# A change to a kernel

A Trainium2 kernel in Tile. Each change is traced through the code before it is run; then its result is given, and at the end why.

## The inputs

From the reference program:

~~~python
D_MODEL = 1024
BATCH = 1
SEQ = 512
DEPTH = 2
CHUNK = 64
N_META = 16
N_HEADS_A = 8
HEAD_DIM = 64
D_A = N_HEADS_A * HEAD_DIM
N_IDX_HEADS = 8
IDX_DIM = HEAD_DIM
TOPK_MAX = 256
POOL_WINDOWS = (2, 4, 8, 16)
N_POOL_GROUPS = len(POOL_WINDOWS)
D_B = D_MODEL // 2
POOL_GROUP_DIM = D_B // N_POOL_GROUPS
Q_BLOCK = 128
ROPE_THETA = 10000.0
EPS = 1e-6
NEG_INF = -1e30
IN_WIDTHS = (D_A, HEAD_DIM, HEAD_DIM, D_A, D_B, D_B, N_IDX_HEADS * IDX_DIM, IDX_DIM, N_IDX_HEADS, 2 * D_MODEL)
D_IN = sum(IN_WIDTHS)
kernel_name = 'hybrid_dsa_pool_gated_block'
_drawn_inputs = setup_inputs
def setup_inputs(seed: int = 0) -> dict:
    key = jax.random.key(seed)
    ks = jax.random.split(key, 12)
    def nrm(k, shape, scale):
        return scale * jax.random.normal(k, shape, jnp.float32)
    return {
        'x': nrm(ks[0], (BATCH, SEQ, D_MODEL), 1.0),
        'meta_tokens': nrm(ks[1], (N_META, D_MODEL), 1.0),
        'norm_gain': 1.0 + nrm(ks[2], (DEPTH, D_MODEL), 0.05),
        'w_in': nrm(ks[3], (DEPTH, D_MODEL, D_IN), D_MODEL ** -0.5),
        'q_norm_gain': 1.0 + nrm(ks[4], (DEPTH, HEAD_DIM), 0.05),
        'k_norm_gain': 1.0 + nrm(ks[5], (DEPTH, HEAD_DIM), 0.05),
        'pool_w': nrm(ks[6], (DEPTH, N_POOL_GROUPS, POOL_GROUP_DIM, POOL_GROUP_DIM), POOL_GROUP_DIM ** -0.5),
        'pool_b': nrm(ks[7], (DEPTH, D_B), 0.02),
        'pool_scale': 1.0 + nrm(ks[8], (DEPTH, D_B), 0.1),
        'w_branch_a': nrm(ks[9], (DEPTH, D_A, D_MODEL), D_A ** -0.5),
        'w_branch_b': nrm(ks[10], (DEPTH, D_B, D_MODEL), D_B ** -0.5),
        'w_out': nrm(ks[11], (DEPTH, D_MODEL, D_MODEL), D_MODEL ** -0.5),
    }
def setup_inputs(seed=0):
    import zlib
    import numpy as np
    out = dict(_drawn_inputs(seed))
    spreads = {}
    factors = {'q_norm_gain': 8.0, 'k_norm_gain': 8.0, 'pool_b': 6.016}
    for name, (base, spread) in spreads.items():
        noise = np.random.default_rng([zlib.crc32(name.encode()), seed]).standard_normal(out[name].shape)
        drawn = base * np.exp(spread * noise) if base else spread * noise
        out[name] = jnp.asarray(drawn.astype(out[name].dtype))
    for name, factor in factors.items():
        out[name] = (out[name] * factor).astype(out[name].dtype)
    return out
~~~

## The kernel

This version passes the check below. Parts that the changes do not touch are left out, as marked.

~~~python
from collections import deque
from contextlib import ExitStack
import concourse.bass as bass
import concourse.tile as tile
from concourse import mybir
from concourse._compat import with_exitstack
F32 = mybir.dt.float32
F32R = mybir.dt.float32r
# ... lines 9 to 15 stand in the diff
NM = 16
NH = 8
HD = 64
EPS = 1e-6
BIG = 1e30
TAKEN = -3e38
# ... lines 22 to 51 stand in the diff
        chunks += [[(w_rows(w_a[l], c, 512), 0)] for c in (0, 512)]
        chunks += [[(w_rows(w_out[l], c, 256), 0)] for c in (0, 256, 512, 768)]
    W = {"load": 0, "prep": 0, "use": 0}
# ... lines 55 to 69 left out
    def w_prep_enqueue():
# ... lines 71 to 79 left out
        def step(s):
            r = raws[c][s]
            a, b = s * kt // 2, (s + 1) * kt // 2
            act.copy(hi[:, a:b], r)
            dve.tensor_sub(lo[:, a:b], r, f(hi[:, a:b]))
            if s == 1:
                del raws[c]
# ... lines 87 to 95 stand in the diff
        w_prep_enqueue()
        return w
    pend = deque()
    fill = deque()
    count = [0]
    rate = [1]
    def later(fn, n=2):
        pend.append((count[0] + n, fn))
    def pump(n=1):
        for _ in range(n):
            while fill:
                try:
                    next(fill[0])
# ... lines 109 to 116 stand in the diff
        for p in due:
# ... lines 118 to 169 stand in the diff
        gk = tmp.tile([128, 64], F32, tag="gk", name="gk", bufs=1)
        gp.tensor_scalar(gk, gains[:, 1, l], -0.125, None, op0=OP.mult)
        gq = gains[:, 0, l]
        def bc(g):
            return g[:, None, :].to_broadcast([128, 5, 64])
# ... lines 175 to 186 stand in the diff
    HT = {}
    def norm_half(l, hf, rstd):
        a, n = (0, HB) if hf == 0 else (HB, T - HB)
        rb = bank("a")
        for t in ((0, 1, 2) if hf == 0 else (3, 4)):
            s, m = TOK[t]
            pe.transpose(rb[:, s - a:s - a + m], rstd[:m, t:t + 1].to_broadcast([m, 128]), ident[:m, :m])
        hi = one.tile([128, KT, n], F32R, tag=f"h{hf}hi", name=f"h{hf}hi")
        lo = one.tile([128, KT, n], F32R, tag=f"h{hf}lo", name=f"h{hf}lo")
        HT[hf] = (hi, lo)
        for k in range(KT):
            t = tmp.tile([128, HB], F32, tag="tt", name="t", bufs=6)
            dve.scalar_tensor_tensor(t[:, :n], res[:, k, a:a + n], parT[:, l * 8 + k:l * 8 + k + 1], rb[:, :n],
                                     op0=OP.mult, op1=OP.mult)
            act.copy(hi[:, k], t[:, :n])
            (gp if k % 2 else dve).tensor_sub(lo[:, k], t[:, :n], f(hi[:, k]))
    def tok_group(t, w):
        s, m = TOK[t]
        hf = 0 if t <= 2 else 1
        o = s - hf * HB
        hi, lo = HT[hf]
        ps = bank("d")
        for k in range(KT):
            for j, (h, ww) in enumerate(((hi, w[0]), (hi, w[1]), (lo, w[0]))):
                pe.matmul(ps[:m, :256], h[:, k, o:o + m], ww[:, k, :], start=k == 0 and j == 0,
                          stop=k == KT - 1 and j == 2)
        return ps
    def dense(w, mt_, hf, o, n, rhs, kt=KT):
        ps = bank("d")
        hi, lo = rhs
        wh, wl = w
        for k in range(kt):
            lh, ll = wh[:, k, mt_ * 128:(mt_ + 1) * 128], wl[:, k, mt_ * 128:(mt_ + 1) * 128]
            for j, (a, b) in enumerate(((lh, hi), (lh, lo), (ll, hi))):
                pe.matmul(ps[:, :n], a, b[:, k, o:o + n], start=k == 0 and j == 0, stop=k == kt - 1 and j == 2)
        return ps
    def swapped(ap, h):
        return ap.rearrange("p (h a d) -> p h a d", h=h, a=2)[:, :, ::-1, :]
    def kv_post(l, t, ps):
        s, m = TOK[t]
        p2 = ps[:m, :256].rearrange("p (g c) -> p g c", g=2)[:, :, 0:64]
        sq = tmp.tile([128, 64], F32, tag="tt", name="sq", bufs=6)
        ss = small(1, "ss")
        act.activation(sq[:m], ps[:m, 0:64], AF.Square, accum_out=ss[:m])
        rk = small(1, "rk")
        inv_rms(rk[:m], ss[:m], HD)
# ... lines 233 to 261 stand in the diff
        t1 = tmp.tile([128, HB], F32, tag="tt", name="t1", bufs=6)
        t2 = tmp.tile([128, HB], F32, tag="tt", name="t2", bufs=6)
        v1 = t1[:m, :256].rearrange("p (h d) -> p h d", h=4)
        if normed:
            sq = tmp.tile([128, HB], F32, tag="tt", name="sq", bufs=6)
            act.activation(sq[:m, :256], ps[:m, :256], AF.Square)
            ss = small(4, "ss4")
            dve.tensor_reduce(ss[:m], sq[:m, :256].rearrange("p (h d) -> p h d", h=4), axis=AX.X, op=OP.add)
            rq = small(4, "rq")
# ... lines 271 to 277 stand in the diff
        gp.tensor_tensor(t1[:m, :256], t1[:m, :256], t2[:m, :256], op=OP.add)
        if normed:
            dve.tensor_tensor(v1, v1, rq[:m, :, None].to_broadcast([m, 4, 64]), op=OP.mult)
        qs = tmp.tile([128, 4, 128], F32R, tag="P", name="qs", bufs=3)
# ... lines 282 to 302 stand in the diff
                SC[i] = tmp.tile([128, n], F32, tag=f"sc{i}", name=f"sc{i}", bufs=1)
                dve.tensor_scalar(SC[i], r[:, :n], wsg[:, i, 0:1], 0.0, op0=OP.mult, op1=OP.add)
            else:
                dve.scalar_tensor_tensor(SC[i], r[:, :n], wsg[:, i, h:h + 1], SC[i], op0=OP.mult, op1=OP.add)
            yield
        if g == 1:
            dve.memset(SC[i][0:64, n - 64:n], -BIG)
    def topk_steps(tiles):
        for rnd in range(16):
# ... lines 312 to 321 stand in the diff
            dve.tensor_scalar(SC[i], SC[i], TAKEN, BIG, op0=OP.not_equal, op1=OP.mult)
            if i == 0:
                dve.memset(SC[0][0:64, n - 64:n], BIG)
# ... lines 325 to 416 stand in the diff
            tp = bank("d" if k % 2 else "a")
            for t in ts_:
                s, m = TOK[t]
# ... lines 420 to 454 stand in the diff
                    dst = qm[:, 4 * g:4 * g + 4, :]
                else:
# ... lines 457 to 468 stand in the diff
            for mi in range(2):
                j = 2 * c + mi
                for hf, a, n, o in halves:
                    ps = dense(w, mi, hf, o, n, HT[hf])
                    th = tmp.tile([128, HB], F32, tag="tt", name="th", bufs=6)
# ... lines 474 to 479 stand in the diff
        mlo = one.tile([128, 4, T], F32R, tag="Alo", name="mlo")
        def mix(j, u, pj, l=l, pw=pw, sb=sb, mhi=mhi, mlo=mlo, halves=halves):
            for hf, a, n, o in halves:
                ps = bank("a")
                pe.matmul(ps[:, :n], pw[:, j, :], pj[:, 16 + a:16 + a + n], start=True, stop=True)
                b = parT[:, 16 + 4 * l + j:17 + 4 * l + j]
                s = psc[:, 4 * l + j:4 * l + j + 1]
                d = sb[:, j, a:a + n]
                dve.scalar_tensor_tensor(d, ps[:, :n], b, d, op0=OP.add, op1=OP.mult)
# ... lines 489 to 499 stand in the diff
                    act.copy(u[:, 16 + a:16 + a + n], ps[:, :n])
                    group_done()
                cur, spare = u, None
# ... lines 503 to 509 stand in the diff
                wnd = float(2 << j)
# ... lines 511 to 517 stand in the diff
            for mi in range(2):
                j = j0 + mi
                if dst is None:
                    ta[j] = tmp.tile([128, T], F32, tag="B", name="ta", bufs=9)
                for hf, a, n, o in halves:
                    ps = dense(w, mi, hf, o, n, HT[hf])
# ... lines 524 to 548 stand in the diff
            w = chunk()
            for mi in range(4):
                j = 4 * c + mi
                for hf, a, n, o in halves:
                    ps = dense(w, mi, hf, a, n, (mhi, mlo), kt=4)
                    d = zb[:, j, a:a + n]
# ... lines 555 to 569 stand in the diff
            Z[hf] = (one.tile([128, KT, nn], F32R, tag=f"h{hf}hi", name=f"z{hf}hi"),
                     one.tile([128, KT, nn], F32R, tag=f"h{hf}lo", name=f"z{hf}lo"))
        for c in range(2):
            w = chunk()
            for mi in range(4):
                j = 4 * c + mi
                for hf, a, n, o in halves:
                    ps = dense(w, mi, hf, a, n, (ahi, alo), kt=4)
                    d = ta[j][:, a:a + n]
                    dve.scalar_tensor_tensor(d, d, 1.0, ps[:, :n], op0=OP.add, op1=OP.mult)
                    dve.tensor_add(d, d, zb[:, j, a:a + n])
                    act.copy(Z[hf][0][:, j, o:o + n], d)
# ... lines 582 to 608 stand in the diff
                    pe.matmul(sp[:m, t:t + 1], sq[:, s:s + m], ones, start=True, stop=True)
# ... lines 610 to 616 stand in the diff
                for t in range(1, 5):
                    s, m = TOK[t]
                    hf = 0 if t <= 2 else 1
                    o = s - hf * HB
                    tp = bank("a")
                    for b in range(2):
                        pe.transpose(tp[:, b * 128:(b + 1) * 128], res[:, 2 * c + b, s:s + 128], ident)
                    rt = tmp.tile([128, HB], F32, tag="tt", name="rt", bufs=6)
                    act.copy(rt[:, :256], tp[:, :256])
                    hi, lo = Z[hf]
                    ps = bank("d")
                    for k in range(KT):
                        for jj, (h, ww) in enumerate(((hi, w[0]), (hi, w[1]), (lo, w[0]))):
                            pe.matmul(ps[:, :256], h[:, k, o:o + m], ww[:, k, :], start=k == 0 and jj == 0,
                                      stop=k == KT - 1 and jj == 2)
                    ot = tmp.tile([128, HB], F32, tag="tt", name="ot", bufs=6)
# ... lines 633 to 640 stand in the diff
    0x3dcccccd, 0x3d99940d, 0x3d6655c2, 0x3d2cba15, 0x3d0186e3, 0x3cc2434f, 0x3c91ad39, 0x3c5a7bf2,
    0x3c23d70a, 0x3bf5b9b0, 0x3bb8449c, 0x3b8a2e77, 0x3b4f3e38, 0x3b1b690d, 0x3ae91528, 0x3aaec98e,
    0x3a83126f, 0x3a44948c, 0x3a136a16, 0x39dd1725, 0x39a5cb60, 0x3978a815, 0x393a7753, 0x390bd472]
def _tables():
    import numpy as np
    inv = np.array(_INV_FREQ, np.uint32).view(np.float32)
    ang = (np.arange(T, dtype=np.float32)[:, None] * inv[None, :]).astype(np.float64)
# ... lines 648 to 661 stand in the diff
    import concourse.bacc as bacc
# ... lines 663 to 669 stand in the diff
    args.append(nc.dram_tensor("out_0_dram", _OUT, F32, kind="ExternalOutput").ap())
    with tile.TileContext(nc) as tc:
        tile_block(tc, *args)
    r = run_bass_kernel_spmd(nc, [arrays], core_ids=[0])
    return r.results[0]["out_0_dram"]
~~~

## The check

Each version is built for the chip and then run in the instruction-level simulator with its race detector on. The run must end, and the outputs must be finite and agree with the reference within bounds. A version can fail by a data race, a semaphore race, a deadlock, NaN or inf, wrong values, a read of memory that it has not written, or a refusal by the build. The simulator fills memory that was never written with NaN and refuses most reads of bytes that still belong to an earlier tile. Tile gives a tile its slot at its first write; tiles of one tag take their slots in the order in which the code first writes them, while other ready work may be reordered; a deadlock over slots is found when the kernel is built.

## Change 1, to the kernel above

~~~diff
--- before.py
+++ after.py
@@ -9,7 +9,8 @@
 AF = mybir.ActivationFunctionType
 OP = mybir.AluOpType
 AX = mybir.AxisListType
-MANUAL = True
+def mark(label):
+    pass
 D = 1024
 KT = D // 128
 T = 528
@@ -22,30 +23,35 @@
 IDX_SCALE = (NH ** -0.5) * (HD ** -0.5)
 TOK = [(0, 16), (16, 128), (144, 128), (272, 128), (400, 128)]
 HB = 272
+NCOL = 968
+LB = 6
+LAG = 2
+R_TOPK = 1.25
+S_TOPK = 2
+R_ATT = 1.05
 NK = [144, 272, 400, 528]
 KPARTS = [[(0, 272)], [(0, 272)], [(0, 400)], [(0, 272), (272, 256)]]
 @with_exitstack
-def tile_block(ctx: ExitStack, tc: tile.TileContext, x, meta, norm_g, w_in, qn_g, kn_g, pool_w, pool_b, pool_s,
-               w_a, w_b, w_out, c_tab, out):
+def tile_block(ctx: ExitStack, tc: tile.TileContext, x, meta, w_in, pool_w, w_a, w_b, w_out, rows, hgain, c_tab, out):
     nc = tc.nc
     pe, act, dve, gp = nc.tensor, nc.scalar, nc.vector, nc.gpsimd
     one = ctx.enter_context(tc.tile_pool(name="one", bufs=1))
     wpool = ctx.enter_context(tc.tile_pool(name="wpool", bufs=2))
     tmp = ctx.enter_context(tc.tile_pool(name="tmp", bufs=2))
     psum = ctx.enter_context(tc.tile_pool(name="psum", bufs=4, space=bass.MemoryType.PSUM))
-    if MANUAL:
-        ctx.enter_context(tc.manual_schedule())
+    ctx.enter_context(tc.manual_schedule(engines={mybir.EngineType.PE}))
     def f(ap):
         return ap.bitcast(F32)
-    def bank(tag):
-        return psum.tile([128, 512], F32, tag=tag, name=tag)
+    BANKS = {"d": 3, "a": 4, "v": 1}
+    def bank(tag, dt=F32):
+        return psum.tile([128, 512], dt, tag=tag, name=tag, bufs=BANKS[tag])
     def w_rows(w, c0, cols):
         return w.rearrange("(k p) e -> p k e", p=128)[:, :, c0:c0 + cols]
     chunks = []
     for l in range(2):
         wi = w_rows(w_in[l], 0, w_in.shape[2])
         chunks.append([(wi[:, :, 512:640], 0), (wi[:, :, 2688:2816], 128)])
-        order = [2176, 2432, 0, 256, 1664, 1920, 1152, 1408, 3784, 640, 896, 4040, 4296, 4552]
+        order = [2176, 2432, 1664, 1920, 1408, 1152, 0, 640, 896, 256, 3784, 4040, 4296, 4552]
         chunks += [[(wi[:, :, c:c + 256], 0)] for c in order]
         chunks += [[(w_rows(w_b[l], c, 512), 0)] for c in (0, 512)]
         chunks += [[(wi[:, :, c:c + 256], 0)] for c in (2760, 3016, 3272, 3528)]
@@ -87,9 +93,11 @@
                 w_load()
         prep_q.append(lambda: step(0))
         prep_q.append(lambda: step(1))
-    def chunk():
+    def flush_prep():
         while prep_q:
             prep_q.popleft()()
+    def chunk():
+        flush_prep()
         c = W["use"]
         W["use"] += 1
         w = ready.pop(c)
@@ -109,8 +117,17 @@
                     break
                 except StopIteration:
                     fill.popleft()
+    credit = [0.0]
+    anchors = deque()
+    def last_dve():
+        for ins in reversed(nc.cur_bb.bb.instructions):
+            if ins.engine == mybir.EngineType.DVE:
+                return ins
     def group_done():
         count[0] += 1
+        anchors.append(last_dve())
+        if len(anchors) > LAG + 1:
+            anchors.popleft()
         if prep_q:
             prep_q.popleft()()
         due = [p for p in pend if p[0] <= count[0]]
@@ -118,52 +135,61 @@
             pend.remove(p)
         for p in due:
             p[1]()
-        pump(rate[0])
+        credit[0] += rate[0]
+        n = int(credit[0])
+        credit[0] -= n
+        pump(n)
     def flush():
         while pend:
             pend.popleft()[1]()
     def drain():
         while fill:
             pump()
-    consts = one.tile([128, 832], F32, name="consts")
+    warm = one.tile([128, 1], F32, name="warm")
+    ones = one.tile([128, 1], F32, name="ones")
+    dve.memset(ones, 1.0)
+    act.activation(warm, ones, AF.Exp)
+    consts = one.tile([128, NCOL], F32, name="consts")
     par = one.tile([32, 128], F32, name="par")
     gains = one.tile([128, 2, 2, 64], F32, name="gains")
     xt = one.tile([128, 4, D], F32, tag="C", name="xt")
     mt = one.tile([16, D], F32, tag="Alo", name="mt")
-    nc.scalar.dma_start(mt, meta)
-    for t in range(2):
-        nc.scalar.dma_start(xt[:, t, :], x[0, t * 128:(t + 1) * 128, :])
-    nc.sync.dma_start(consts[:, :128], c_tab[:, :128])
+    dma = nc.sync.dma_start
+    dma(consts[:, :328], c_tab[:, :328])
+    dma(mt, meta)
+    dma(xt[:, 0, :], x[0, 0:128, :])
+    dma(par, rows)
+    dma(xt[:, 1, :], x[0, 128:256, :])
     w_load()
     for t in range(2, 4):
-        nc.scalar.dma_start(xt[:, t, :], x[0, t * 128:(t + 1) * 128, :])
-    gp.dma_start(par[0:16], norm_g.rearrange("l (k p) -> (l k) p", p=128))
-    gp.dma_start(par[16:24], pool_b.rearrange("l (k p) -> (l k) p", p=128))
-    gp.dma_start(par[24:32], pool_s.rearrange("l (k p) -> (l k) p", p=128))
-    gp.dma_start(consts[:, 128:], c_tab[:, 128:])
-    gp.dma_start(gains[:, 0], bass.AP(tensor=qn_g.tensor, offset=qn_g.offset, ap=[[0, 128], [64, 2], [1, 64]]))
-    gp.dma_start(gains[:, 1], bass.AP(tensor=kn_g.tensor, offset=kn_g.offset, ap=[[0, 128], [64, 2], [1, 64]]))
+        dma(xt[:, t, :], x[0, t * 128:(t + 1) * 128, :])
+    dma(consts[:, 328:], c_tab[:, 328:])
+    dma(gains, bass.AP(tensor=hgain.tensor, offset=hgain.offset, ap=[[0, 128], [128, 2], [64, 2], [1, 64]]))
     w_load()
     ident = consts[:, 0:128]
-    ctab = consts[:, 128:448].rearrange("p (t d) -> p t d", t=5)
-    stab = consts[:, 448:768].rearrange("p (t d) -> p t d", t=5)
-    rect = consts[:, 768:832].rearrange("p (g c) -> p g c", g=4)
-    ones = one.tile([128, 1], F32, name="ones")
-    dve.memset(ones, 1.0)
+    rect = consts[:, 128:192].rearrange("p (g c) -> p g c", g=4)
+    repl = consts[:16, 192:320]
+    hmask = consts[:, 320:328]
+    ctab = consts[:, 328:648].rearrange("p (t d) -> p t d", t=5)
+    stab = consts[:, 648:968].rearrange("p (t d) -> p t d", t=5)
+    identr = one.tile([128, 128], F32R, name="identr")
+    act.copy(identr, ident)
     mhalf = one.tile([128, 1], F32, name="mhalf")
     dve.memset(mhalf, -0.5)
     parT = one.tile([128, 32], F32, name="parT")
     psc = one.tile([128, 8], F32, name="psc")
     res = one.tile([128, KT, T], F32, name="res")
-    KK = one.tile([128, 4, T], F32R, name="KK")
+    KK = one.tile([128, 2, T], F32R, name="KK")
+    KI = {}
     V = one.tile([128, 4, 64], F32, name="V")
     VM = one.tile([16, 64], F32, name="VM")
     wab = one.tile([128, 4, NH], F32, name="wab")
     wsg = one.tile([128, 4, NH], F32, name="wsg")
     Cq = one.tile([128, 5, 64], F32, name="Cq")
     Sq = one.tile([128, 5, 64], F32, name="Sq")
-    CK = one.tile([128, 5, 2, 64], F32, name="CK")
-    SK = one.tile([128, 5, 2, 64], F32, name="SK")
+    Ck = one.tile([128, 5, 64], F32, name="Ck")
+    Sk = one.tile([128, 5, 64], F32, name="Sk")
+    BV = one.tile([128, 4, 2, 64], F32, name="BV")
     def small(n, name):
         return tmp.tile([128, n], F32, tag=f"sm{n}", name=name, bufs=6)
     def tables(l):
@@ -175,12 +201,9 @@
         def sw(g):
             return g.rearrange("p (a d) -> p a d", a=2)[:, None, ::-1, :].to_broadcast([128, 5, 2, 32])
         s4 = stab.rearrange("p t (a d) -> p t a d", a=2)
-        gp.tensor_tensor(CK[:, :, 0, :], ctab, bc(gk), op=OP.mult)
-        gp.tensor_tensor(SK[:, :, 0, :].rearrange("p t (a d) -> p t a d", a=2), s4, sw(gk), op=OP.mult)
-        gp.tensor_copy(CK[:, :, 1, :], ctab)
-        gp.tensor_copy(SK[:, :, 1, :], stab)
-        gp.tensor_tensor(Cq, ctab, bc(gq), op=OP.mult)
-        gp.tensor_tensor(Sq.rearrange("p t (a d) -> p t a d", a=2), s4, sw(gq), op=OP.mult)
+        for tab, g, w in ((Ck, gk, Sk), (Cq, gq, Sq)):
+            gp.tensor_tensor(tab, ctab, bc(g), op=OP.mult)
+            gp.tensor_tensor(w.rearrange("p t (a d) -> p t a d", a=2), s4, sw(g), op=OP.mult)
     def inv_rms(o, i, n):
         gp.tensor_scalar(o, i, 1.0 / n, EPS, op0=OP.mult, op1=OP.add)
         gp.tensor_tensor(o, o, mhalf[:o.shape[0], :1].to_broadcast(list(o.shape)), op=OP.pow)
@@ -233,29 +256,38 @@
         t1 = tmp.tile([128, HB], F32, tag="tt", name="t1", bufs=6)
         t2 = tmp.tile([128, HB], F32, tag="tt", name="t2", bufs=6)
         v1 = t1[:m, :128].rearrange("p (g d) -> p g d", g=2)
-        dve.tensor_tensor(v1, p2, CK[:m, t], op=OP.mult)
-        dve.tensor_tensor(t2[:m, :128].rearrange("p (g a d) -> p g a d", g=2, a=2),
-                          p2.rearrange("p g (a d) -> p g a d", a=2)[:, :, ::-1, :],
-                          SK[:m, t].rearrange("p g (a d) -> p g a d", a=2), op=OP.mult)
+        for g, (C, S) in enumerate(((Ck, Sk), (ctab, stab))):
+            dve.tensor_tensor(v1[:, g], p2[:, g], C[:m, t], op=OP.mult)
+            dve.tensor_tensor(t2[:m, 64 * g:64 * g + 64].rearrange("p (a d) -> p a d", a=2),
+                              p2[:, g].rearrange("p (a d) -> p a d", a=2)[:, ::-1, :],
+                              S[:m, t].rearrange("p (a d) -> p a d", a=2), op=OP.mult)
         if t:
-            act.copy(V[:, t - 1, :], ps[:, 64:128])
+            act.activation(V[:, t - 1, :], ps[:, 64:128], AF.Copy, scale=0.5)
             act.activation(wab[:, t - 1], ps[:, 192:200], AF.Abs, scale=IDX_SCALE)
             act.activation(wsg[:, t - 1], ps[:, 192:200], AF.Sign)
         else:
-            act.copy(VM, ps[:m, 64:128])
+            act.activation(VM, ps[:m, 64:128], AF.Copy, scale=0.5)
+            def meta_values():
+                rp = bank("a")
+                pe.matmul(rp[:, :64], repl, VM, start=True, stop=True)
+                for h in range(NH):
+                    dve.tensor_scalar(BV[:, h // 2, h % 2, :], rp[:, :64], hmask[:, h:h + 1], None, op0=OP.mult)
+            later(meta_values, 3)
         dve.tensor_add(t1[:m, :128], t1[:m, :128], t2[:m, :128])
         dve.tensor_scalar(t1[:m, :64], t1[:m, :64], rk[:m], None, op0=OP.mult)
         ks = tmp.tile([128, 4, 128], F32R, tag="P", name="ks", bufs=3)
         k4 = ks[:m].rearrange("p (g a) (b d) -> p g a b d", g=2, b=2)
         b1 = v1[:, :, None, :].to_broadcast([m, 2, 2, 64])
-        dve.tensor_copy(k4[:, :, 0], b1)
+        act.copy(k4[:, :, 0], b1)
         dve.tensor_sub(k4[:, :, 1], b1, f(k4[:, :, 0]))
         def trans():
-            tp = bank("a")
+            tp = bank("a", F32R)
             for j in range(4):
-                pe.transpose(tp[:, j * 128:j * 128 + m], f(ks[:m, j, :]), ident[:m, :m])
-            act.copy(KK[:, :, s:s + m], tp.rearrange("p (j c) -> p j c", j=4)[:, :, :m])
-        later(trans)
+                pe.transpose(tp[:, j * 128:j * 128 + m], ks[:m, j, :], identr[:m, :m])
+            t4 = f(tp).rearrange("p (g j c) -> p g j c", g=2, j=2)
+            act.copy(KK[:, :, s:s + m], t4[:, 0, :, :m])
+            act.copy(KI[0][:, :, s:s + m], t4[:, 1, :, :m])
+        later(trans, 4)
     def q_post(t, ps, normed, dst):
         s, m = TOK[t]
         p3 = ps[:m, :256].rearrange("p (h d) -> p h d", h=4)
@@ -271,7 +303,7 @@
             inv_rms(rq[:m], ss[:m], HD)
             C, S = Cq[:m, t], Sq[:m, t]
         else:
-            C, S = CK[:m, t, 1], SK[:m, t, 1]
+            C, S = ctab[:m, t], stab[:m, t]
         dve.tensor_tensor(v1, p3, C[:, None, :].to_broadcast([m, 4, 64]), op=OP.mult)
         dve.tensor_tensor(t2[:m, :256].rearrange("p (h a d) -> p h a d", h=4, a=2), swapped(ps[:m, :256], 4),
                           S.rearrange("p (a d) -> p a d", a=2)[:, None, :, :].to_broadcast([m, 4, 2, 32]), op=OP.mult)
@@ -282,21 +314,21 @@
         act.copy(qs[:m, :, 0:64], v1)
         dve.tensor_sub(qs[:m, :, 64:128], v1, f(qs[:m, :, 0:64]))
         def trans():
-            tp = bank("a")
+            tp = bank("a", F32R)
             for h in range(4):
-                pe.transpose(tp[:, h * 128:h * 128 + m], f(qs[:m, h, :]), ident[:m, :m])
-            act.copy(dst, tp.rearrange("p (h c) -> p h c", h=4)[:, :, :m])
-        later(trans)
+                pe.transpose(tp[:, h * 128:h * 128 + m], qs[:m, h, :], identr[:m, :m])
+            act.copy(dst, f(tp).rearrange("p (h c) -> p h c", h=4)[:, :, :m])
+        later(trans, 4)
     SC = {}
     def index_steps(i, g, qS):
         n = NK[i]
         for hh in range(4):
             h = 4 * g + hh
-            r = tmp.tile([128, 544], F32, tag="L", name="r", bufs=5)
+            r = tmp.tile([128, 544], F32, tag="L", name="r", bufs=LB)
             for o, w in KPARTS[i]:
                 ps = bank("a")
-                pe.matmul(ps[:, :w], qS[:, hh, :], KK[:, 2, o:o + w], start=True, stop=False)
-                pe.matmul(ps[:, :w], qS[:, hh, :], KK[:, 3, o:o + w], start=False, stop=True)
+                pe.matmul(ps[:, :w], qS[:, hh, :], KI[0][:, 0, o:o + w], start=True, stop=False)
+                pe.matmul(ps[:, :w], qS[:, hh, :], KI[0][:, 1, o:o + w], start=False, stop=True)
                 e = min(w, n - o)
                 act.activation(r[:, o:o + e], ps[:, :e], AF.Relu, scale=wab[:, i, h:h + 1])
             if h == 0:
@@ -312,10 +344,12 @@
             m8 = {}
             for i in tiles:
                 m8[i] = small(8, "m8")
-                dve.max(m8[i], SC[i])
+                with tc.issue_after(anchors[0]):
+                    dve.max(m8[i], SC[i])
             yield
             for i in tiles:
-                dve.match_replace(SC[i], m8[i], SC[i], TAKEN)
+                with tc.issue_after(anchors[0]):
+                    dve.match_replace(SC[i], m8[i], SC[i], TAKEN)
             yield
         for i in tiles:
             n = NK[i]
@@ -325,92 +359,130 @@
         yield
     QS = {}
     SIL = {}
-    def attn_steps(i, g):
-        n = NK[i]
-        qS = QS[i, g]
-        L, mn, sm, rs = [], small(4, "mn"), small(4, "sm"), small(4, "rs")
-        for hh in range(4):
-            lt = tmp.tile([128, 544], F32, tag="L", name="lt", bufs=5)
-            L.append(lt)
-            for pi, (o, w) in enumerate(KPARTS[i]):
-                ps = bank("a")
-                pe.matmul(ps[:, :w], qS[:, hh, :], KK[:, 0, o:o + w], start=True, stop=False)
-                pe.matmul(ps[:, :w], qS[:, hh, :], KK[:, 1, o:o + w], start=False, stop=True)
-                e = min(w, n - o)
-                dve.tensor_tensor_reduce(lt[:, o:o + e], ps[:, :e], SC[i][:, o:o + e], 1.0,
-                                         3e38 if pi == 0 else mn[:, hh:hh + 1], op0=OP.add, op1=OP.min,
-                                         accum_out=mn[:, hh:hh + 1])
-            act.activation(lt[:, :n], lt[:, :n], AF.Exp, scale=-1.0, bias=mn[:, hh:hh + 1],
-                           accum_out=sm[:, hh:hh + 1])
+    split_q = []
+    def attention(ensure):
+        st, pvs, pms = {}, {}, {}
+        def logits(u):
+            i, j = divmod(u, 4)
+            n = NK[i]
+            mn, sm, rs = small(2, "mn"), small(2, "sm"), small(2, "rs")
+            if j == 0:
+                ensure(i)
+                pms[i] = tmp.tile([128, NH, 16], F32, tag="pm", name="pm")
+            L = []
+            for hh in range(2):
+                h = 2 * j + hh
+                qS = QS[i, h // 4][:, h % 4, :]
+                lt = tmp.tile([128, 544], F32, tag="L", name="lt", bufs=LB)
+                L.append(lt)
+                for pi, (o, w) in enumerate(KPARTS[i]):
+                    ps = bank("a")
+                    pe.matmul(ps[:, :w], qS, KK[:, 0, o:o + w], start=True, stop=False)
+                    pe.matmul(ps[:, :w], qS, KK[:, 1, o:o + w], start=False, stop=True)
+                    e = min(w, n - o)
+                    dve.tensor_tensor_reduce(lt[:, o:o + e], ps[:, :e], SC[i][:, o:o + e], 1.0,
+                                             3e38 if pi == 0 else mn[:, hh:hh + 1], op0=OP.add, op1=OP.min,
+                                             accum_out=mn[:, hh:hh + 1])
+                act.activation(lt[:, :n], lt[:, :n], AF.Exp, scale=-1.0, bias=mn[:, hh:hh + 1],
+                               accum_out=sm[:, hh:hh + 1])
+            dve.reciprocal(rs, sm)
+            for hh in range(2):
+                act.activation(L[hh][:, 16:n], L[hh][:, 16:n], AF.Copy, scale=rs[:, hh:hh + 1])
+                dve.tensor_scalar(pms[i][:, 2 * j + hh, :], L[hh][:, 0:16], rs[:, hh:hh + 1], None, op0=OP.mult)
+            st[u] = L
+        def turn(u):
+            i = u // 4
+            L = st[u]
+            pts = []
+            for b0 in range(1, i + 2, 2):
+                bs = [b for b in (b0, b0 + 1) if b <= i + 1]
+                tp = bank("a")
+                for x_, b in enumerate(bs):
+                    for p in range(2):
+                        c = (2 * x_ + p) * 128
+                        pe.transpose(tp[:, c:c + 128], L[p][:, TOK[b][0]:TOK[b][0] + 128], ident)
+                pt = tmp.tile([128, 4, 128], F32, tag="P", name="pt", bufs=3)
+                act.copy(pt[:, :2 * len(bs)], tp[:, :256 * len(bs)].rearrange("p (a c) -> p a c", c=128))
+                pts.append((bs, pt))
+            st[u] = pts
+        def values(u):
+            i, j = divmod(u, 4)
+            if j == 0:
+                pvs[i] = bank("v")
+            for bs, pt in st.pop(u):
+                for x_, b in enumerate(bs):
+                    for p in range(2):
+                        pe.matmul(pvs[i][64 * p:64 * p + 64, j * 128:(j + 1) * 128], V[:, b - 1, :],
+                                  pt[:, 2 * x_ + p, :], start=j == 0 and b == 1, stop=False, skip_group_check=True)
+        def meta_turn(i):
+            tp = bank("a")
+            pe.transpose(tp[:, :128], pms[i].rearrange("p h c -> p (h c)"), ident)
+            pt = tmp.tile([128, 128], F32, tag="ptm", name="ptm", bufs=1)
+            act.copy(pt, tp[:, :128])
+            pms[i] = pt
+        def meta_values(i):
+            for j in range(4):
+                pe.matmul(pvs[i][:, j * 128:(j + 1) * 128], BV[:, j].rearrange("p a d -> p (a d)"), pms[i],
+                          start=False, stop=True, skip_group_check=True)
+            s = TOK[i + 1][0]
+            dst = SIL["a"][:, :, s:s + 128]
+            dve.tensor_tensor(dst, pvs[i].rearrange("p (a c) -> p a c", a=4), dst, op=OP.mult)
+            split_q.append((s, 128))
+        for u in range(-2, 17):
+            if u + 2 < 16:
+                logits(u + 2)
+            if u >= 1:
+                values(u - 1)
+                if u % 4 == 0:
+                    meta_values(u // 4 - 1)
             yield
-        dve.reciprocal(rs, sm)
-        for hh in range(4):
-            dve.tensor_scalar(L[hh][:, :n], L[hh][:, :n], rs[:, hh:hh + 1], 0.5, op0=OP.mult, op1=OP.mult)
-        yield
-        pv = bank("a")
-        prev = None
-        def pvmm(b, pt):
-            k = 16 if b == 0 else 128
-            for p in range(2):
-                pe.matmul(pv[64 * p:64 * p + 64, :256], VM if b == 0 else V[:, b - 1, :],
-                          pt[:k, p].rearrange("p a c -> p (a c)"), start=b == 0, stop=b == i + 1)
-        for b in range(i + 2):
-            s, m = TOK[b]
-            tp = bank("a")
-            for hh in range(4):
-                c = (hh % 2) * 2 + hh // 2
-                pe.transpose(tp[:m, c * 128:(c + 1) * 128], L[hh][:, s:s + m], ident)
-            pt = tmp.tile([128, 2, 2, 128], F32, tag="P", name="pt", bufs=3)
-            src = tp[:m].rearrange("p (a b c) -> p a b c", a=2, b=2)
-            if b % 2:
-                act.copy(pt[:m], src)
-            else:
-                dve.tensor_copy(pt[:m], src)
-            if prev:
-                pvmm(*prev)
-            prev = (b, pt)
+            if 0 <= u < 16:
+                turn(u)
+                if u % 4 == 3:
+                    meta_turn(u // 4)
             yield
-        pvmm(*prev)
-        s = TOK[i + 1][0]
-        dst = SIL["a"][:, 2 * g:2 * g + 2, s:s + 128]
-        dve.tensor_tensor(dst, pv[:, :256].rearrange("p (a c) -> p a c", a=2), dst, op=OP.mult)
-        yield
     def meta_attn(qm):
         ps = bank("a")
         q = qm.rearrange("p h c -> p (h c)")
         pe.matmul(ps[:, :16], q, KK[:, 0, 0:16], start=True, stop=False)
         pe.matmul(ps[:, :16], q, KK[:, 1, 0:16], start=False, stop=True)
         mn, sm = small(1, "mmn"), small(1, "msm")
-        lt = tmp.tile([128, 544], F32, tag="L", name="lt", bufs=5)
+        lt = tmp.tile([128, 544], F32, tag="L", name="lt", bufs=LB)
         dve.tensor_reduce(mn, ps[:, :16], axis=AX.X, op=OP.min)
         act.activation(lt[:, :16], ps[:, :16], AF.Exp, scale=-1.0, bias=mn, accum_out=sm)
         yield
         rs = small(1, "mrs")
         dve.reciprocal(rs, sm)
-        dve.tensor_scalar(lt[:, :16], lt[:, :16], rs, 0.5, op0=OP.mult, op1=OP.mult)
+        dve.tensor_scalar(lt[:, :16], lt[:, :16], rs, None, op0=OP.mult)
         yield
         tp = bank("a")
         pe.transpose(tp[:16, :128], lt[:, :16], ident)
         pt = tmp.tile([128, 4, 2, 16], F32, tag="P", name="pt", bufs=3)
         dve.tensor_copy(pt[:16], tp[:16, :128].rearrange("p (a b c) -> p a b c", a=4, b=2))
         yield
-        pv = bank("a")
+        pv = bank("v")
         for p in range(2):
             pe.matmul(pv[64 * p:64 * p + 64, :64], VM, pt[:16, :, p, :], start=True, stop=True)
         dst = SIL["a"][:, :, 0:16]
         dve.tensor_tensor(dst, pv[:, :64].rearrange("p (a c) -> p a c", a=4), dst, op=OP.mult)
+        split_q.append((0, 16))
         yield
     ss0 = one.tile([128, 5], F32, name="ss0")
     rstd = one.tile([128, 5], F32, name="rstd0")
     dve.memset(ss0, 1.0)
     junk = one.tile([128, D], F32, tag="Ahi", name="junk")
+    junk2 = one.tile([128, D], F32, tag="D", name="junk2")
     def x_half(hf):
         a, n = (0, HB) if hf == 0 else (HB, T - HB)
         ts_ = (0, 1, 2) if hf == 0 else (3, 4)
         for t in ts_:
             s, m = TOK[t]
             src = mt if t == 0 else xt[:, t - 1, :]
-            act.activation(junk[:m], src, AF.Square, accum_out=ss0[:m, t:t + 1])
+            if t:
+                act.activation(junk[:m], src, AF.Square, accum_out=ss0[:m, t:t + 1])
+            else:
+                dve.scalar_tensor_tensor(junk2[:m], src, 1.0, src, op0=OP.mult, op1=OP.mult,
+                                         accum_out=ss0[:m, t:t + 1])
         c = slice(0, 3) if hf == 0 else slice(3, 5)
         inv_rms(rstd[:, c], ss0[:, c], D)
         for k in range(KT):
@@ -420,35 +492,56 @@
                 src = mt if t == 0 else xt[:, t - 1, :]
                 pe.transpose(tp[:, s - a:s - a + m], src[:, k * 128:(k + 1) * 128], ident[:m, :m])
             (act.copy if k % 2 else dve.tensor_copy)(res[:, k, a:a + n], tp[:, :n])
+    mark("start")
     tp = bank("a")
     pe.transpose(tp[:, :32], par, ident[:32, :32])
     dve.tensor_copy(parT, tp[:, :32])
     dve.tensor_scalar(psc, parT[:, 24:32], 0.5, None, op0=OP.mult)
-    tables(0)
     w_prep_enqueue()
     x_half(0)
+    flush_prep()
     norm_half(0, 0, rstd)
-    x_half(1)
-    norm_half(0, 1, rstd)
+    def second_half():
+        x_half(1)
+        tables(0)
+        norm_half(0, 1, rstd)
+    hooks = {2: second_half}
     for l in range(2):
         full = [(0, 0, HB, 0), (1, HB, T - HB, 0)]
         halves = full if l == 0 else [(0, 16, HB - 16, 16), (1, HB, T - HB, 0)]
+        mark(f"{l}kv")
+        wk = chunk()
+        flush_prep()
         w = chunk()
-        rate[0] = 1
-        for t in range(5):
-            kv_post(l, t, tok_group(t, w))
+        KI[0] = one.tile([128, 2, T], F32R, tag="C", name="KI")
+        rate[0] = 3
+        held = []
+        def index_queries(t, g, w):
+            qi = tmp.tile([128, 4, 128], F32R, tag="B", name="qi", bufs=9)
+            q_post(t, tok_group(t, w), False, qi)
+            later(lambda: fill.append(index_steps(t - 1, g, qi)), 5)
+        for e, (what, t) in enumerate((("k", 0), ("k", 1), ("k", 2), ("q", 1), ("q", 2), ("k", 3), ("k", 4),
+                                       ("q", 3), ("q", 4))):
+            if e in hooks:
+                hooks[e]()
+            if what == "k":
+                held.append((t, tok_group(t, wk)))
+                if l or t >= 2:
+                    for tt, ps in held:
+                        kv_post(l, tt, ps)
+                    held.clear()
+            else:
+                index_queries(t, 0, w)
             group_done()
-        rate[0] = 3
-        for g in range(2):
-            w = chunk()
-            for t in range(1, 5):
-                qi = tmp.tile([128, 4, 128], F32R, tag="B", name="qi", bufs=9)
-                q_post(t, tok_group(t, w), False, qi)
-                later(lambda i=t - 1, g=g, qi=qi: fill.append(index_steps(i, g, qi)), 3)
-                group_done()
+        mark(f"{l}qidx")
+        w = chunk()
+        for t in range(1, 5):
+            index_queries(t, 1, w)
+            group_done()
         if l == 0:
             qm = one.tile([128, NH, 16], F32R, name="qm")
-        for g in range(2):
+        def queries(g):
+            mark(f"{l}q")
             w = chunk()
             for t in range(0 if l == 0 else 1, 5):
                 if t == 0:
@@ -457,12 +550,7 @@
                     dst = QS[t - 1, g] = tmp.tile([128, 4, 128], F32R, tag="B", name="qq", bufs=9)
                 q_post(t, tok_group(t, w), True, dst)
                 group_done()
-        flush()
-        if l == 0:
-            tables(1)
-        drain()
-        rate[0] = 2
-        fill.append(topk_steps([0, 1, 2, 3]))
+        mark(f"{l}gate_b")
         sb = one.tile([128, 4, T], F32, tag="D", name="silb")
         for c in range(2):
             w = chunk()
@@ -474,6 +562,7 @@
                     act.activation(th[:, :n], ps[:, :n], AF.Tanh, scale=0.5)
                     dve.scalar_tensor_tensor(sb[:, j, a:a + n], th[:, :n], 1.0, ps[:, :n], op0=OP.add, op1=OP.mult)
                     group_done()
+        mark(f"{l}u_b")
         pw = one.tile([128, 4, 128], F32, tag="pw", name="pw")
         nc.sync.dma_start(pw, pool_w[l].rearrange("g c d -> c g d"))
         mhi = one.tile([128, 4, T], F32R, tag="Ahi", name="mhi")
@@ -489,11 +578,15 @@
                 act.activation(mhi[:, j, a:a + n], d, AF.Copy, scale=s)
                 dve.scalar_tensor_tensor(mlo[:, j, a:a + n], d, s, f(mhi[:, j, a:a + n]), op0=OP.mult,
                                          op1=OP.subtract)
-        for c in range(2):
+        drain()
+        rate[0] = R_TOPK
+        fill.append(topk_steps([0, 1]))
+        fill.append(topk_steps([2, 3]))
+        for c in (1, 0):
             w = chunk()
-            for mi in range(2):
+            for mi in (1, 0):
                 j = 2 * c + mi
-                u = tmp.tile([128, 544], F32, tag="L", name="u", bufs=5)
+                u = tmp.tile([128, 544], F32, tag="L", name="u", bufs=LB)
                 gp.memset(u[:, 0:16], 0.0)
                 for hf, a, n, o in full:
                     ps = dense(w, mi, hf, o, n, HT[hf])
@@ -503,7 +596,7 @@
                 for e in range(j + 1):
                     d = 1 << e
                     lo_ = 2 * d - 1
-                    nxt = spare if spare is not None else tmp.tile([128, 544], F32, tag="L", name="us", bufs=5)
+                    nxt = spare if spare is not None else tmp.tile([128, 544], F32, tag="L", name="us", bufs=LB)
                     gp.tensor_tensor(nxt[:, lo_:544], cur[:, lo_:544], cur[:, lo_ - d:544 - d], op=OP.add)
                     spare = cur if cur is not u else None
                     cur = nxt
@@ -511,7 +604,25 @@
                 gp.tensor_tensor(cur[:, 16:32], cur[:, 16:32], rect[:, j, :], op=OP.mult)
                 dve.scalar_tensor_tensor(cur[:, 16:544], cur[:, 16:544], 1.0 / wnd, u[:, 16:544], op0=OP.mult,
                                          op1=OP.subtract)
-                later(lambda j=j, u=u, cur=cur: mix(j, u, cur), 3)
+                later(lambda j=j, u=u, cur=cur: mix(j, u, cur), 4)
+        queries(0)
+        mark(f"{l}gate_a")
+        sa = one.tile([128, 4, T], F32, tag="D", name="sila")
+        SIL["a"] = sa
+        for c in range(2):
+            w = chunk()
+            for mi in range(2):
+                j = 2 * c + mi
+                for hf, a, n, o in halves:
+                    ps = dense(w, mi, hf, o, n, HT[hf])
+                    th = tmp.tile([128, HB], F32, tag="tt", name="th", bufs=6)
+                    act.activation(th[:, :n], ps[:, :n], AF.Tanh, scale=0.5)
+                    dve.scalar_tensor_tensor(sa[:, j, a:a + n], th[:, :n], 1.0, ps[:, :n], op0=OP.add, op1=OP.mult)
+                    group_done()
+        queries(1)
+        if l == 0:
+            tables(1)
+        mark(f"{l}mergeb")
         zb = one.tile([128, KT, T], F32, tag="C", name="zb")
         ta = {}
         def merge(w, j0, dst):
@@ -524,25 +635,31 @@
                     act.activation(ta[j][:, a:a + n] if dst is None else dst[:, j, a:a + n], ps[:, :n], AF.Tanh,
                                    scale=0.5)
                     group_done()
-        merge(chunk(), 0, zb)
-        flush()
-        sa = one.tile([128, 4, T], F32, tag="D", name="sila")
-        SIL["a"] = sa
-        for c in range(2):
-            w = chunk()
-            for mi in range(2):
-                j = 2 * c + mi
-                for hf, a, n, o in halves:
-                    ps = dense(w, mi, hf, o, n, HT[hf])
-                    th = tmp.tile([128, HB], F32, tag="tt", name="th", bufs=6)
-                    act.activation(th[:, :n], ps[:, :n], AF.Tanh, scale=0.5)
-                    dve.scalar_tensor_tensor(sa[:, j, a:a + n], th[:, :n], 1.0, ps[:, :n], op0=OP.add, op1=OP.mult)
-                    group_done()
-        if l == 0:
-            fill.append(meta_attn(qm))
-        for i in range(4):
-            for g in range(2):
-                fill.append(attn_steps(i, g))
+        w = chunk()
+        merge(w, 0, zb)
+        sel = list(fill)
+        fill.clear()
+        def both():
+            def select(n):
+                while n and sel:
+                    try:
+                        next(sel[0])
+                        n -= 1
+                    except StopIteration:
+                        sel.pop(0)
+            if l == 0:
+                yield from meta_attn(qm)
+            part = 0.0
+            def ensure(i):
+                while len(sel) > (1 if i < 2 else 0):
+                    select(1)
+            for _ in attention(ensure):
+                part += S_TOPK
+                select(int(part))
+                part -= int(part)
+                yield
+        fill.append(both())
+        rate[0] = R_ATT
         for c in range(1, 4):
             merge(chunk(), 2 * c, zb)
         for c in range(2):
@@ -555,15 +672,20 @@
                     dve.scalar_tensor_tensor(d, d, 1.0, ps[:, :n], op0=OP.add, op1=OP.mult)
                     if hf:
                         group_done()
+        ahi = one.tile([128, 4, T], F32R, tag="Ahi", name="ahi")
+        alo = one.tile([128, 4, T], F32R, tag="Alo", name="alo")
+        def splits():
+            while split_q:
+                a, n = split_q.pop(0)
+                act.copy(ahi[:, :, a:a + n], sa[:, :, a:a + n])
+                dve.tensor_sub(alo[:, :, a:a + n], sa[:, :, a:a + n], f(ahi[:, :, a:a + n]))
+        mark(f"{l}mergea")
         for c in range(4):
             merge(chunk(), 2 * c, None)
+            splits()
         drain()
-        ahi = one.tile([128, 4, T], F32R, tag="Ahi", name="ahi")
-        alo = one.tile([128, 4, T], F32R, tag="Alo", name="alo")
-        for hf, a, n, o in halves:
-            for j in range(4):
-                act.copy(ahi[:, j, a:a + n], sa[:, j, a:a + n])
-                dve.tensor_sub(alo[:, j, a:a + n], sa[:, j, a:a + n], f(ahi[:, j, a:a + n]))
+        splits()
+        mark(f"{l}y_a")
         Z = {}
         for hf, a, n, o in halves:
             nn = HB if hf == 0 else T - HB
@@ -582,27 +704,25 @@
                     gp.tensor_sub(Z[hf][1][:, j, o:o + n], d, f(Z[hf][0][:, j, o:o + n]))
                     if hf:
                         group_done()
+        mark(f"{l}w_out")
         if l == 0:
-            sq = tmp.tile([128, 544], F32, tag="L", name="sqs", bufs=5)
+            sq = tmp.tile([128, 544], F32, tag="L", name="sqs", bufs=LB)
             rstd = one.tile([128, 5], F32, name="rstd1")
             mm = one.tile([128, 5], F32, name="msq")
             dve.memset(mm, 1.0)
-            for c in range(4):
-                w = chunk()
-                for mi in range(2):
-                    j = 2 * c + mi
-                    for hf, a, n, o in halves:
-                        ps = dense(w, mi, hf, o, n, Z[hf])
-                        d = res[:, j, a:a + n]
-                        dve.scalar_tensor_tensor(d, ps[:, :n], 0.5, d, op0=OP.mult, op1=OP.add)
-                        if j == 0:
-                            act.activation(sq[:, a:a + n], d, AF.Square)
-                        else:
-                            t = tmp.tile([128, HB], F32, tag="tt", name="tq", bufs=6)
-                            act.activation(t[:, :n], d, AF.Square)
-                            gp.tensor_tensor(sq[:, a:a + n], sq[:, a:a + n], t[:, :n], op=OP.add)
-                        group_done()
-            for hf in range(2):
+            def out_group(w, mi, j, halves):
+                for hf, a, n, o in halves:
+                    ps = dense(w, mi, hf, o, n, Z[hf])
+                    d = res[:, j, a:a + n]
+                    dve.scalar_tensor_tensor(d, ps[:, :n], 0.5, d, op0=OP.mult, op1=OP.add)
+                    if j == 0:
+                        act.activation(sq[:, a:a + n], d, AF.Square)
+                    else:
+                        t = tmp.tile([128, HB], F32, tag="tt", name="tq", bufs=6)
+                        act.activation(t[:, :n], d, AF.Square)
+                        gp.tensor_tensor(sq[:, a:a + n], sq[:, a:a + n], t[:, :n], op=OP.add)
+                    group_done()
+            def stats(hf):
                 sp = bank("a")
                 for t in ((0, 1, 2) if hf == 0 else (3, 4)):
                     s, m = TOK[t]
@@ -610,7 +730,21 @@
                     dve.tensor_copy(mm[:m, t:t + 1], sp[:m, t:t + 1])
                 c = slice(0, 3) if hf == 0 else slice(3, 5)
                 inv_rms(rstd[:, c], mm[:, c], D)
-                norm_half(1, hf, rstd)
+            for c in range(2):
+                w = chunk()
+                for mi in range(2):
+                    out_group(w, mi, 2 * c + mi, halves)
+            w2 = chunk()
+            flush_prep()
+            w3 = chunk()
+            for hs in (halves[:1], halves[1:]):
+                for c, w in ((2, w2), (3, w3)):
+                    for mi in range(2):
+                        out_group(w, mi, 2 * c + mi, hs)
+                if hs[0][0] == 0:
+                    later(lambda: stats(0), 1)
+                    later(lambda: norm_half(1, 0, rstd), 2)
+            hooks = {1: lambda: stats(1), 2: lambda: norm_half(1, 1, rstd)}
         else:
             for c in range(4):
                 w = chunk()
@@ -633,8 +767,7 @@
                     dve.scalar_tensor_tensor(ot[:, :256], ps[:, :256], 0.5, rt[:, :256], op0=OP.mult, op1=OP.add)
                     nc.sync.dma_start(out[0, s - 16:s + 112, c * 256:(c + 1) * 256], ot[:, :256])
                     group_done()
-_INS = ['x', 'meta_tokens', 'norm_gain', 'w_in', 'q_norm_gain', 'k_norm_gain', 'pool_w', 'pool_b', 'pool_scale',
-        'w_branch_a', 'w_branch_b', 'w_out']
+_INS = ['x', 'meta_tokens', 'w_in', 'pool_w', 'w_branch_a', 'w_branch_b', 'w_out']
 _OUT = (1, 512, 1024)
 _INV_FREQ = [
     0x3f800000, 0x3f3ff911, 0x3f0ff59a, 0x3ed7e89b, 0x3ea1e89b, 0x3e72d423, 0x3e361887, 0x3e088d77,
@@ -648,14 +781,16 @@
     cos, sin = np.cos(ang), np.sin(ang)
     c = np.concatenate([cos, cos], axis=1)
     s = np.concatenate([-sin, sin], axis=1)
-    tab = np.zeros((128, 832), np.float32)
+    tab = np.zeros((128, NCOL), np.float32)
     tab[:, :128] = np.eye(128)
-    for t, (a, n) in enumerate(TOK):
-        tab[:n, 128 + 64 * t:192 + 64 * t] = c[a:a + n]
-        tab[:n, 448 + 64 * t:512 + 64 * t] = s[a:a + n]
     for g in range(4):
         w = 2 << g
-        tab[:, 768 + 16 * g:784 + 16 * g] = w / np.minimum(np.arange(1, 17), w)
+        tab[:, 128 + 16 * g:144 + 16 * g] = w / np.minimum(np.arange(1, 17), w)
+    tab[:16, 192:320] = np.tile(np.eye(16), (1, 8))
+    tab[:, 320:328] = np.repeat(np.eye(8), 16, axis=0)
+    for t, (a, n) in enumerate(TOK):
+        tab[:n, 328 + 64 * t:392 + 64 * t] = c[a:a + n]
+        tab[:n, 648 + 64 * t:712 + 64 * t] = s[a:a + n]
     return tab
 def kernel(**inputs):
     import numpy as np
@@ -663,7 +798,10 @@
     from concourse.bass_utils import run_bass_kernel_spmd
     nc = bacc.Bacc("TRN2", target_bir_lowering=False, num_devices=1)
     arrays, args = {}, []
-    given = [(name, np.ascontiguousarray(inputs[name])) for name in _INS] + [("tables", _tables())]
+    given = [(name, np.ascontiguousarray(inputs[name])) for name in _INS]
+    rows = [np.asarray(inputs[n]).reshape(-1, 128) for n in ('norm_gain', 'pool_b', 'pool_scale')]
+    heads = [np.asarray(inputs[n]).reshape(-1) for n in ('q_norm_gain', 'k_norm_gain')]
+    given += [("rows", np.concatenate(rows)), ("head_gains", np.concatenate(heads)), ("tables", _tables())]
     for name, a in given:
         arrays[f"in_{name}_dram"] = a
         args.append(nc.dram_tensor(f"in_{name}_dram", a.shape, mybir.dt.from_np(a.dtype), kind="ExternalInput").ap())
~~~

### Trace

1. Hunks in order.
 - `MANUAL` gone, `mark` stub added; constants `NCOL`, `LB=6`, `LAG`, rates.
 - New signature; `manual_schedule(engines={PE})`; PSUM tags d=3, a=4, v=1; chunk order permuted.
 - `flush_prep` split out; `anchors`, fractional `credit` in `group_done`.
 - Prologue DMAs all on sync; `consts` is 968 columns wide; new `warm`, `identr`, `BV`, `Ck`, `Sk`; `KK` halves, `KI` lives in tag "C".
 - `kv_post`, `q_post`: F32R transposes, delay 4; V scaled by 0.5; `meta_values` builds `BV`.
 - Index steps read `KI`; top-k uses `issue_after`; attention rewritten as a 16-unit pipeline (tags L, P, pm, ptm, v).
 - `junk2` in tag "D"; layer loop reordered with `held`, `hooks`, `both`, `splits`; `w_out` of layer 0 split by halves; host packs `rows`, `head_gains`, tables.

2. PSUM: 3+4+1 = 8 banks of [128,512] 4-byte, exactly the eight 2 KiB banks that the Trainium skill's PSUM page gives. It fits.

3. Host packing. `rows`: norm_gain 16, pool_b 8, pool_scale 8 rows = 32, matching `par [32,128]` and `parT[:, 24:32]`. `head_gains` is q(2×64), then k; the AP `[128,2],[64,2],[1,64]` puts q in `gains[:,0]`, k in `gains[:,1]`. Tables: 128 identity, 64 rect, 128 `repl`, 8 `hmask`, then 320+320 = 968. Argument order equals the signature. Closed.

4. Weight order. Columns: q 0, gate_a 640, u_b 1152, gate_b 1664, index queries 2176. Uses: 2176, 2432 index; 1664, 1920 gate_b; u with `for c in (1, 0)` gets 1408, 1152; `queries(0)` 0; gate_a 640, 896; `queries(1)` 256; then 3784 onward and `w_b`. All match.

5. Two chunks held at once: does `wk` plus `w` deadlock wpool? `flush_prep()` splits chunk 1, `chunk()` queues the split of chunk 2. That split may need `wk`'s slot, free after k4 at e=6. PE needs chunk 2 only after e=8, and ACT and DVE are not held to program order, so the split waits alone. The allocation lines of `w_prep_enqueue` are left out. `w2`/`w3` have the same shape, and the next user comes in layer 1.

6. Bank "d" in layer 0: at e=2 the held k0, k1 occupy two of three banks, and `x_half(1)` takes a "d" bank for k=1,3,5,7. Each is copied out at once, so with slots taken from a free pool the third bank cycles; k2 then takes it. Beyond its own matmuls and its turn for `tt` slots behind `norm_half(0, 1)`, `kv_post` of k0 waits only for `tables(0)`, which is GpSimd work on DMA'd data. No cycle.

7. Tag "P", bufs 3, with delay 4. At e=2, count 2, three `ks` are written; their `trans` are due at count 6, during e=5. Meanwhile qs of q1, q2 and ks of k3 want slots: six wanted, three present. Is it a deadlock? PE order is q1, q2, the `meta_values` matmul, k3, trans(0). The q1, q2 and k3 matmuls need "d" banks freed by `kv_post` reads, which write tt tiles, not `qs`. Waiting q1 and q2 keep one t1 each: two of six tt slots, leaving four for k3's sq, t1, t2. PE reaches trans(0), which frees a slot. The same holds in steady state: qs(t+3) waits on trans(t), which PE reaches after tok_group(t+3), independent of qs(t+3). ACT is free to pass a blocked copy; only PE is manual. Closed.

8. Index timing in layer 0. q1 traced at count 3, its trans due 7, its steps due 8. Tile i=0 reads `KI` columns 0:272, tokens t≤2, whose trans are due 6. i=2 reads to 400: k3 trans due 9, index due 12. i=3 reads to 528: k4 trans due 10, index later. All writes are traced first. `KI` takes tag "C" after `xt`, last read in `x_half(1)` at e=2, before the first trans; `zb` follows `drain()`, after the last `KI` read. Closed.

9. Tag "D": `junk2`, `sb`, `sa`. `sb` is last used by `mix`; the last `later(...,4)` is due on the fourth group of `queries(0)`, which has five groups in layer 0 and four in layer 1. So `mix(0)` is traced before `sa`'s first write. Exactly enough.

10. The removed `flush()`: `queries(1)`'s last trans is registered at C and due C+4, at the third group of `merge(w, 0, zb)`, which has four. `QS` is written before `both` starts.

11. Tag "L", six slots. Pools: at j=1, cur3, cur2, u, two `us` = 5. Attention: `logits(u+2)` is traced before `turn(u)`, so units u, u+1, u+2 hold 6; unit u−1 was turned earlier in PE order. Exactly six. The `meta_attn` tile is finished first. Tag P: `turn(u)` makes at most two `pt` (i=3: [1,2],[3,4]), freed by `values` before `turn(u+1)`. "pm": i and i+1 overlap, two slots.

12. Tag "B", nine slots: eight `QS`, then `ta`. From `rate = 1.05`, 12 merge groups and 8 w_b groups precede `ta[0]`: about 21 steps. `ta[j]` is written after about 1.05·(20+2j) steps. In layer 0 `logits(v)` runs at step 5+2v after four meta steps. `ta[j]` needs j freed tiles: `logits(2j−1)`, step 3+4j. j=4: 19 against 29; j=7: 31 against 35. Free, whichever tile comes first; layer 1 is four steps ahead. No slot cycle.

13. The "v" bank. `start=j == 0 and b == 1` for p=0 and p=1: each clears bits over the bank in its own two quadrants (the Trainium skill, PSUM: bank × quadrants written). Columns of j=1..3 then find clear bits and overwrite; b≥2 adds. `meta_values` adds with start False after all four j. The DVE read follows; the next `bank("v")` waits for it. Values: `BV[p,j,a]` is nonzero only where p//16 = 2j+a, and the transposed `pms` has rows (h,c), so output (a,d) sums c for head 2j+a. Half p holds head 2j+p in `pvs`. The factor 0.5 moved into V and VM, once each.

14. Top-k gating: `ensure(i)` runs `sel` until one list is left for i<2, none for i≥2; lists [0,1] and [2,3]. `logits` reads final `SC`. If the first list ended earlier, `sel` holds one already. `issue_after(anchors[0])` points at an earlier DVE instruction, so with the data dependencies alone it forms no cycle.

15. `ahi`/`alo`: created after the last `mhi`/`mlo` matmul. `split_q` carries 0:16 in layer 0 and the four 128-column tiles; layer 1 reads only from column 16. `drain()` and `splits()` precede use. Covered.

16. Layer boundary: `norm_half(1,0)` comes two groups into the hf=1 pass, when all `Z[0]` reads and hf=0 residuals are traced. `stats(1)` and `norm_half(1,1)` run before k2 and k3; k0–k2 read `HT[0]` only. `sqs` stays until e=1.

17. Operands. F32R transpose out, in and identity share a dtype; `identr`, `ks`, `qs` are written as F32R. `f(tp)` bitcasts a whole tile, where `rearrange` already applies to tiles. GpSimd touches SBUF only. `accum_out` on DVE `scalar_tensor_tensor` sums the squares if it adds; the Trainium skill does not say more.

18. Space growth: KK −4224, Ck/Sk −2560; consts +544, identr +512, BV +2048, L +2176, ptm +512, pm +1024, sm2 +192 or so: about +300 bytes. The total cannot be formed, as the w_prep lines are left out.

19. No fault is found. The riskiest access is the qs/ks oversubscription of tag P; step 7 closes it. Leftover risks are a builder refusal and a slot deadlock. The forecast is a pass.

Verdict before the run: it passes the check (chance of passing: 77 in 100).

### Result

The version passed the check.

## Why change 1 passed

A near version read memory that it had not written, or went out of bounds:

~~~text
RuntimeError: Attempt to read data for sbuf tensor Ck_111 (id: 29) accessed memory that's uninitialized
~~~

From that version to this one:

~~~diff
--- before.py
+++ after.py
@@ -26,8 +26,8 @@
 NCOL = 968
 LB = 6
-LAG = 1
-R_TOPK = 1.0
+LAG = 2
+R_TOPK = 1.25
 S_TOPK = 2
-R_ATT = 1.15
+R_ATT = 1.05
 NK = [144, 272, 400, 528]
 KPARTS = [[(0, 272)], [(0, 272)], [(0, 400)], [(0, 272), (272, 256)]]
@@ -361,5 +361,5 @@
     SIL = {}
     split_q = []
-    def attention():
+    def attention(ensure):
         st, pvs, pms = {}, {}, {}
         def logits(u):
@@ -368,4 +368,5 @@
             mn, sm, rs = small(2, "mn"), small(2, "sm"), small(2, "rs")
             if j == 0:
+                ensure(i)
                 pms[i] = tmp.tile([128, NH, 16], F32, tag="pm", name="pm")
             L = []
@@ -515,4 +516,5 @@
         KI[0] = one.tile([128, 2, T], F32R, tag="C", name="KI")
         rate[0] = 3
+        held = []
         def index_queries(t, g, w):
             qi = tmp.tile([128, 4, 128], F32R, tag="B", name="qi", bufs=9)
@@ -524,5 +526,9 @@
                 hooks[e]()
             if what == "k":
-                kv_post(l, t, tok_group(t, wk))
+                held.append((t, tok_group(t, wk)))
+                if l or t >= 2:
+                    for tt, ps in held:
+                        kv_post(l, tt, ps)
+                    held.clear()
             else:
                 index_queries(t, 0, w)
@@ -635,16 +641,21 @@
         fill.clear()
         def both():
-            att = attention()
+            def select(n):
+                while n and sel:
+                    try:
+                        next(sel[0])
+                        n -= 1
+                    except StopIteration:
+                        sel.pop(0)
             if l == 0:
                 yield from meta_attn(qm)
-            todo = sel
-            for _ in att:
-                for _ in range(S_TOPK):
-                    while todo:
-                        try:
-                            next(todo[0])
-                            break
-                        except StopIteration:
-                            todo.pop(0)
+            part = 0.0
+            def ensure(i):
+                while len(sel) > (1 if i < 2 else 0):
+                    select(1)
+            for _ in attention(ensure):
+                part += S_TOPK
+                select(int(part))
+                part -= int(part)
                 yield
         fill.append(both())
~~~

The easiest place to break is the start of layer 0. `kv_post` reads `Ck` through `dve.tensor_tensor(v1[:, g], p2[:, g], C[:m, t], op=OP.mult)` and `Sk` in the next `dve.tensor_tensor`. Their only writer is `tables`, and for layer 0 it now sits inside `second_half`, run by `hooks = {2: second_half}` at `e` = 2. The groups at `e` = 0 and 1 are k0 and k1, so their post-processing must not be written before the hook.

`held.append((t, tok_group(t, wk)))` with `if l or t >= 2` ensures this. The matmuls of k0 and k1 are issued at once. Their three `kv_post` calls, with k2's, come after `hooks[e]()` has written the tables. In layer 1 the test `l` lets them run directly, because `tables(1)` stands after `queries(1)` in layer 0.

The near version called `kv_post(l, t, tok_group(t, wk))` directly, and its run stopped on a read of `Ck_111` that was "uninitialized". The reader is likely k0's multiply; the message names only the tensor. The rule comes from the code and the message: Tile draws dependencies in the order the code writes accesses, so a read written before its first write waits for nothing.

The trace in hindsight. The forecast was right. Step 6 came closest: "`kv_post` of k0 waits only for `tables(0)`" names the dependency, but no step asked whether `tables(0)` is written first, and step 19 put the main risk in tag P.

Step 11: "cur3, cur2, u, two `us` = 5" is 4; `mix(3)` falls due at the second group of j=1, before its `us` tiles are written.

Step 18: "about +300 bytes" is +224: 7008 added less 6784 removed, by its own terms.

Steps 5 and 18 rest on left-out lines, step 6 on a free-pool assumption, and step 17 on a guess about `accum_out`. The pass settles the build, slot and accumulation doubts for the checker; no chip run is shown.

To carry over. When a change moves a table's setup into a hook at a later loop trip, find each reader in the trips before that hook and check that the code writes it after the hook, for every layer.
